# A change to a kernel

A Trainium2 kernel in raw Bass. Each change is traced through the code before it is run; then its result is given, and at the end why.

## The inputs

From the reference program:

~~~python
D_MODEL = 1024
BATCH = 1
SEQ = 256
DEPTH = 4
GRID_W = 64
CTX_LEN = 256
N_MIXERS = 3
N_CONV_LAYERS = (DEPTH + 2) // 3
N_SSM_LAYERS = (DEPTH + 1) // 3
N_ATTN_LAYERS = DEPTH // 3
DEEPNORM_ALPHA = (2 * DEPTH) ** 0.25
DEEPNORM_BETA = (8 * DEPTH) ** -0.25
LN_EPS = 1e-5
RMS_EPS = 1e-6
CONV_WIDTH = 31
SSM_D_INNER = 2 * D_MODEL
SSM_HEAD_DIM = 64
SSM_HEADS = SSM_D_INNER // SSM_HEAD_DIM
SSM_GROUPS = 8
SSM_HPG = SSM_HEADS // SSM_GROUPS
SSM_STATE = 128
SSM_CONV_WIDTH = 5
SSM_CHUNK = 128
SSM_BC = SSM_GROUPS * SSM_STATE
SSM_XBC = SSM_D_INNER + 2 * SSM_BC
SSM_IN = SSM_D_INNER + SSM_XBC + 2 * SSM_HEADS
ATTN_HEAD_DIM = 64
ATTN_HEADS = D_MODEL // ATTN_HEAD_DIM
ATTN_KV_HEADS = 4
ATTN_Q_PER_KV = ATTN_HEADS // ATTN_KV_HEADS
ATTN_QKV = (ATTN_HEADS + 2 * ATTN_KV_HEADS) * ATTN_HEAD_DIM
ATTN_BLOCK = 128
ROPE_THETA = 10000.0
FFN_HIDDEN = -(-8 * D_MODEL // (3 * 256)) * 256
F32 = jnp.float32
kernel_name = "hybrid_conv_ssd_gqa_diffusion_trunk"
~~~

The reference program's inputs, by name, type and shape:

~~~text
x: float32 [1, 256, 1024]
c: float32 [1, 1024]
ctx: float32 [1, 256, 1024]
c_ctx: float32 [1024]
ada_w: float32 [4, 1024, 6144]
ada_b: float32 [4, 6144]
ln_mix_g: float32 [4, 1024]
ln_mix_b: float32 [4, 1024]
ln_ffn_g: float32 [4, 1024]
ln_ffn_b: float32 [4, 1024]
ffn_w1: float32 [4, 1024, 2816]
ffn_w3: float32 [4, 1024, 2816]
ffn_w2: float32 [4, 2816, 1024]
conv_pw1_w: float32 [2, 1024, 2048]
conv_pw1_b: float32 [2, 2048]
conv_dw_w: float32 [2, 31, 1024]
conv_dw_b: float32 [2, 1024]
conv_norm_g: float32 [2, 1024]
conv_norm_b: float32 [2, 1024]
conv_pw2_w: float32 [2, 1024, 1024]
conv_pw2_b: float32 [2, 1024]
ssm_in_w: float32 [1, 1024, 6208]
ssm_conv_w: float32 [1, 5, 4096]
ssm_conv_b: float32 [1, 4096]
ssm_a_log: float32 [1, 64]
ssm_dt_bias: float32 [1, 64]
ssm_d: float32 [1, 32]
ssm_norm_g: float32 [1, 2048]
ssm_out_w: float32 [1, 2048, 1024]
attn_qkv_w: float32 [1, 1024, 1536]
attn_q_norm: float32 [1, 64]
attn_k_norm: float32 [1, 64]
attn_out_w: float32 [1, 1024, 1024]
~~~

## The kernel

This version passes the check below. Parts that the changes do not touch are left out, as marked.

~~~python
from contextlib import ExitStack
import numpy as np
import concourse.bass as bass
from concourse import mybir
F32 = mybir.dt.float32
F32R = mybir.dt.float32r
ALU = mybir.AluOpType
ACT = mybir.ActivationFunctionType
P = 128
D = 1024
KT = D // P
SEG = 256
N = 2 * SEG
DEPTH = 4
MIX, FFN = 0, 1
# ... lines 16 to 20 left out
FH = -(-8 * D // (3 * 256)) * 256
HT = FH // P
FG = HT // 2
# ... lines 24 to 26 left out
HD = 64
CW = 5
XW = SEG + CW - 1
CH = 128
NC = N // CH
CONV_LAYERS, SSM_LAYER, ATTN_LAYER = (0, 3), 1, 2
UNIT = 8 * P
CHUNKS = 6 * D // N
MIXER_UNITS = {0: 24, 1: 65, 2: 20, 3: 24}
FFN_UNITS = 4 * FG + 2 * FG
def mix_base(L):
    return sum(MIXER_UNITS[i] + FFN_UNITS for i in range(L))
def ffn_base(L):
    return mix_base(L) + MIXER_UNITS[L]
UNITS = ffn_base(DEPTH - 1) + FFN_UNITS
NORMS = [("conv", 0), (MIX, 0), (FFN, 0), (MIX, 1), (FFN, 1), (MIX, 2), (FFN, 2), ("conv", 3), (MIX, 3), (FFN, 3)]
OPERANDS = [((MIX, 0), 8), (("conv", 0), 8), ((FFN, 0), 8), ((MIX, 1), 8), (("ssm", 1), 16), ((FFN, 1), 8), ((MIX, 2), 8),
            (("attn", 2), 8), ((FFN, 2), 8), ((MIX, 3), 8), (("conv", 3), 8), ((FFN, 3), 8)]
X_BASE = {key: sum(n for _, n in OPERANDS[:i]) for i, (key, _) in enumerate(OPERANDS)}
def params():
    at, out = 0, {}
# ... lines 48 to 57 left out
PAR, NPAR = params()
CST = {"ident": 0, "mask_f": 128, "mask_b": 256, "rot": 384, "headmean": 512, "cos": 640, "sin": 896, "sel": 1152}
NCST = 1154
def program(nc, xT, condT, par_d, cst_d, adaw, wstream, out_d, layers=DEPTH):
    root = ExitStack()
    with root:
        def sb(name, shape, dt=F32, scope=root):
            return scope.enter_context(nc.sbuf_tensor(name, shape, dt))
# ... lines 66 to 68 left out
        xh = sb("xh", [P, KT, N], F32R)
        xl = sb("xl", [P, KT, N], F32R)
        raw = sb("raw", [P, 4, UNIT])
        wh = sb("wh", [P, 2, UNIT], F32R)
        wl = sb("wl", [P, 2, UNIT], F32R)
        par = sb("par_sb", [P, NPAR])
        cst = sb("cst_sb", [P, NCST])
# ... lines 76 to 80 left out
        tmp = sb("tmp", [P, 2, N])
        act_tmp = sb("act_tmp", [P, 2, N])
# ... lines 83 to 85 left out
        bank = [root.enter_context(nc.psum_tensor(f"bank{i}", [P, N], F32)) for i in range(8)]
        with ExitStack() as s:
            ada = sb("ada", [P, 2, 4, N], F32, s)
            hidh = sb("hidh", [P, HT * N], F32R, s)
            hidl = sb("hidl", [P, HT * N], F32R, s)
# ... lines 91 to 95 left out
        with ExitStack() as s:
            yall = sb("yall", [P, 16 * N], F32, s)
            with ExitStack() as s2:
# ... lines 99 to 108 left out
                tokq = sb("tokq", [P, 4, NC, 64], F32, s2)
                tg = sb("tg", [P, 4 * NC, 2, HPG], F32, s2)
                pick = sb("pick", [P, 2 * HPG, P], F32, s2)
                sconv = sb("sconv_g", [P, 4, CW + 1], F32, s2)
            with ExitStack() as s2:
# ... lines 114 to 122 stand in the diff
        raw_landed = [sem(f"raw_landed{i}") for i in range(4)]
        hi_ready = sem("hi_ready")
        split_ready = sem("split_ready")
        split_free = sem("split_free")
# ... lines 127 to 136 left out
        x_ready = sem("x_ready")
        ah_ready = sem("ah_ready")
        y_done = sem("y_done")
# ... lines 140 to 188 left out
        qkv_free = sem("qkv_free")
# ... lines 190 to 192 left out
        hsq_ready = sem("hsq_ready")
        hms_done = sem("hms_done")
        hrs_ready = sem("hrs_ready")
        hn_ready = sem("hn_ready")
        rot_done = sem("rot_done")
        rope_done = sem("rope_done")
        q_ready = sem("q_ready")
        sc_done = sem("sc_done")
        mx_ready = sem("mx_ready")
        ex_ready = sem("ex_ready")
        pr_ready = sem("pr_ready")
        ptr_done = sem("ptr_done")
        pt_ready = sem("pt_ready")
        pv_done = sem("pv_done")
        STATES = ((6, 0), (6, 1), (7, 0), (3, 0), (3, 1), (7, 1))
# ... lines 208 to 218 stand in the diff
        def modc(L, m, k, c):
            at = (m * KT + k) * 2 + c
            return mod[:, L % 2, at:at + 1]
        def half(a):
            return a.rearrange("p (s t) -> p s t", s=2)
        def lname(which):
            return ("mix", "ffn")[which]
        used = sum(mix_base(1) if L == 0 else MIXER_UNITS[L] + FFN_UNITS for L in range(layers))
        block = root.enter_context(nc.Block())
        @block.sync
        def _(sp):
            sp.dma_start(par[:, :], par_d).then_inc(par_landed, 16)
# ... lines 231 to 245 left out
            for k in range(KT):
                sp.wait_ge(h_ready, KT * (2 * layers - 1) + k + 1)
                if layers == DEPTH:
                    sp.dma_start(out_d[:, k, :], h[:, k, SEG:N]).then_inc(out_landed, 16)
                else:
                    sp.dma_start(out_d[:, k, :], h[:, k, :]).then_inc(out_landed, 16)
            sp.wait_ge(out_landed, 16 * KT)
# ... lines 253 to 268 stand in the diff
                if used_before is not None:
# ... lines 270 to 289 stand in the diff
                    act.wait_ge(x_ready, X_BASE[which, L] + k + 1)
                    for c in segs(L):
                        t = slice(c * SEG, (c + 1) * SEG)
                        if biased:
                            ins = act.activation(h[:, k, t], h[:, k, t], ACT.Identity, scale=ALPHA,
                                                 bias=gbias[:, k, c:c + 1])
# ... lines 296 to 298 left out
            def norm_scale(kind, L, src):
                li = NORMS.index((kind, L))
                act.preload_act_table_set("natural_log_exp_and_others")
                for m in range(KT):
# ... lines 303 to 305 left out
                    act.activation(act_tmp[:, m % 2, tok(L)], src(m), ACT.Square).then_inc(sq_ready, 1)
                act.wait_ge(sq_used, KT * li + KT)
                act.activation(rs[:, tok(L)], bank[1][:, tok(L)], ACT.Ln, bias=col("eps_ln", 0))
                act.drain()
                act.activation(rs[:, tok(L)], rs[:, tok(L)], ACT.Exp, scale=-0.5).then_inc(rstd_ready, 1)
            def norm_bias(kind, L):
                li = NORMS.index((kind, L))
                for m in range(KT):
                    act.wait_ge(n_ready, KT * li + m + 1)
                    act.activation(h[:, m, tok(L)], h[:, m, tok(L)], ACT.Identity,
                                   bias=col(f"ln_{lname(kind)}_b{L}", m)).then_inc(h_ready, 1)
            def conv_mixer(L):
                j = CONV_LAYERS.index(L)
# ... lines 319 to 325 stand in the diff
                        else:
                            act.wait_ge(split_free, unit_done(mix_base(L) + g * 4 + 3))
                        act.wait_ge(cpair_free[L], g * 2 + p + 1)
# ... lines 329 to 344 stand in the diff
                    load_ada(c0, 0, None)
# ... lines 346 to 356 stand in the diff
                        else:
                            act.wait_ge(split_free, unit_done(ffn_base(L) + g * 4 + 3))
# ... lines 359 to 366 stand in the diff
                if role < 2:
                    act.activation(zs[:, role, :], bank[role][:, :], ACT.Silu).then_inc(proj_read, 1)
                else:
                    r = role - 2
                    act.activation(xraw[:, r, :, 2:2 + SEG], half(bank[r % 2][:, :]), ACT.Copy).then_inc(proj_read, 1)
            def ssm_silu(g, par, r):
                act.wait_ge(conv_done, g * 4 + r + 1)
                act.activation(xc[:, par, r, :], tmp[:, r % 2, :], ACT.Silu).then_inc(xc_ready, 1)
            def ssm_group(it, gg):
                g = it * 2 + gg
                last = isinstance(it, int) and gg == 1
# ... lines 378 to 384 left out
                def unit(r):
                    ssm_project(it * 12 + (5 + 6 * gg + r), r)
                    high_part(base + r, it, 12)
# ... lines 388 to 408 left out
            def ssm_mixer():
# ... lines 410 to 440 left out
                for g in range(GROUPS):
# ... lines 442 to 450 left out
                    act.drain()
                    act.activation(rs[:, :], rs[:, :], ACT.Exp, scale=-0.5).then_inc(grs_ready, 1)
                    if g:
                        high_part(b + 50 + g)
                high_parts(b + 58, b + 67)
            def attn_mixer():
# ... lines 457 to 463 stand in the diff
                        if t < 3:
# ... lines 465 to 498 stand in the diff
                load_ada(0, slot, None)
            act.activation(cond[:, :, 0:2], condraw[:, :, :], ACT.Silu).then_inc(cond_ready, 1)
            with act.Fori(0, CHUNKS - 1) as c:
# ... lines 502 to 504 left out
            for L in range(layers):
# ... lines 506 to 512 left out
                norm_scale(MIX, L, lambda m: h[:, m, tok(L)])
                norm_bias(MIX, L)
                residual(L, FFN)
                ffn(L)
                norm_scale(FFN, L, lambda m: h[:, m, tok(L)])
# ... lines 518 to 524 stand in the diff
                        before(t)
# ... lines 526 to 546 stand in the diff
                    pe.wait_ge(z_ready, KT * li + m + 1)
                    mm = pe.matmul(bank[0][:, tok(L)], meanm[:, :], src(m), start=m == 0, stop=m == KT - 1)
                mm.then_inc(mean_done, 1)
# ... lines 550 to 553 left out
            def ada_rows(c):
                for s in range(2):
# ... lines 556 to 559 left out
                    mm.then_inc(ada_used, 1)
            def ada_columns(c):
                pe.wait_ge(ada_row, c + 1)
                for q in range(4):
                    mm = pe.matmul(bank[5][:, 2 * q:2 * q + 2], adarow[:, q * P:(q + 1) * P],
                                   cst[:, CST["sel"]:CST["sel"] + 2], start=True, stop=True)
                mm.then_inc(ada_col, 1)
            def conv_mixer(L):
                def before(t):
                    if t % 2 == 0:
                        pe.wait_ge(cpair_free[L], g * 2 + t // 2 + 1)
# ... lines 571 to 577 stand in the diff
                out_product(mix_base(L) + 16, L, "conv")
            def ffn(L):
                def before(t):
                    if t % 2 == 0:
                        pe.wait_ge(pair_free[L], g * 2 + t // 2 + 1)
# ... lines 583 to 589 stand in the diff
                        if L + 1 < layers and ku == 2:
                            ada_columns(g + CHUNKS * (L + 1))
                if L + 1 < layers:
                    ada_rows(CHUNKS * (L + 1) + FG)
# ... lines 594 to 600 stand in the diff
                    if s == 1 and L + 1 < layers:
# ... lines 602 to 615 stand in the diff
                n = q + mix_base(SSM_LAYER)
                pe.wait_ge(split_ready, n + 1)
                for k in range(KT):
                    w = slice(k * P, (k + 1) * P)
                    for i, (a, b) in enumerate(((wh, xh), (wl, xh), (wh, xl))):
                        mm = pe.matmul(to[:, :], a[:, slot, w], b[:, k, :], start=k == 0 and i == 0,
                                       stop=k == KT - 1 and i == 2)
                mm.then_inc(split_free, 1)
            ORDER = ((0, 1, 2, 3), (1, 0, 3, 2))
# ... lines 625 to 630 left out
                def unit(r):
                    q = it * 12 + (5 + 6 * gg + r)
                    pe.wait_ge(proj_read, it * 12 + (3 + 6 * gg + r))
                    one_tile(q, (mix_base(SSM_LAYER) + 5 + 6 * gg + r) % 2, bank[r % 2])
# ... lines 635 to 703 left out
            def ssm_mixer():
# ... lines 705 to 727 left out
                def x16(k):
                    a, b = (xh, xl) if k < KT else (x2h, x2l)
                    return a[:, k % KT, :], b[:, k % KT, :]
                def group_square(g):
# ... lines 732 to 734 left out
                    for e in range(2):
                        mm = pe.matmul(bank[4 + g % 2][:, :], meanm[:, :], act_tmp[:, e, :], start=e == 0, stop=e == 1)
                    mm.then_inc(gsq_used, 1)
                group_square(0)
                for s in range(2):
                    for ku in range(8):
                        if s == 0 and ku + 1 < GROUPS:
# ... lines 742 to 811 stand in the diff
            with pe.Fori(0, CHUNKS) as c:
# ... lines 813 to 825 left out
        def _(dve):
# ... lines 827 to 834 left out
            def finish_mod(L):
                dve.drain()
                for m in (1, 4):
                    s = mod[:, L % 2, m * 16:m * 16 + 16]
                    last = dve.tensor_scalar(s, s, 1.0, None, ALU.add)
                if L in CONV_LAYERS:
                    gate = mod[:, L % 2, 32:48].rearrange("p (k c) -> p k c", c=2)
                    b = col(f"pw2_b{CONV_LAYERS.index(L)}", 0, KT)
                    for c in range(2):
                        dve.tensor_tensor(gbias[:, :, c], gate[:, :, c], b, ALU.mult)
                dve.drain()
            def modulate(L, which, k):
                if (which, L) == (MIX, 0):
# ... lines 848 to 861 stand in the diff
                    s, t = divmod(m, 4)
                    if t < 3:
                        dve.wait_ge(y_done, 6 * (2 * L + which) + 3 * s + t + 1)
                    else:
                        dve.wait_ge(split_free, unit_done(n_sweep[s]))
# ... lines 867 to 891 left out
            def conv_mixer(L):
# ... lines 893 to 925 left out
                for m in range(KT):
                    dve.wait_ge(silu_ready, KT * j + m + 1)
                    dve.tensor_copy(xh[:, m, tok(L)], z(m))
                    dve.drain()
                    dve.tensor_tensor(xl[:, m, tok(L)], z(m), xh[:, m, tok(L)].bitcast(F32), ALU.subtract
                                      ).then_inc(x_ready, 1)
            def ffn(L):
                dve.memset(credit[:, 2:3], 0.0).then_inc(pair_free[L], 2)
                with dve.Fori(0, FG) as g:
                    if L + 1 < layers:
                        ada_to_sbuf(g + CHUNKS * (L + 1))
# ... lines 937 to 943 stand in the diff
                        dve.tensor_tensor(hidh[:, at], s, y, ALU.mult).then_inc(pair_free[L], 1)
                        dve.drain()
                        dve.tensor_tensor(hidl[:, at], tmp[:, p, tok(L)], hidh[:, at].bitcast(F32), ALU.subtract
# ... lines 947 to 951 left out
            def ssm_conv(g, r):
                if r == 0:
                    at = PAR["sconv"][0]
# ... lines 955 to 974 left out
            ORDER = ((0, 1, 2, 3), (1, 0, 3, 2))
# ... lines 976 to 979 left out
                def wide(a, n):
                    shape = list(a.shape)
                    return a.unsqueeze(len(shape)).broadcast_to(shape + [n])
# ... lines 983 to 1068 left out
            def ssm_mixer():
# ... lines 1070 to 1128 left out
                for g in range(GROUPS):
# ... lines 1130 to 1136 left out
                    dve.drain()
                    for e in range(2):
                        k = 2 * g + e
                        a, b = (xh, xl) if k < KT else (x2h, x2l)
                        dve.tensor_tensor(b[:, k % KT, :], tmp[:, e, :], a[:, k % KT, :].bitcast(F32), ALU.subtract
                                          ).then_inc(x_ready, 1)
                    dve.memset(credit[:, 2:3], 0.0).then_inc(grs_used, 1)
            def attn_mixer():
                dve.wait_ge(vt_done, 1)
# ... lines 1146 to 1194 stand in the diff
            dve.wait_ge(par_landed, 48)
            with dve.Fori(0, CHUNKS) as c:
# ... lines 1197 to 1222 left out
def head_order():
    heads = [8 * (j // 4) + j % 4 + 4 * e for j in range(8) for e in range(2)]
    return np.concatenate([np.arange(HD) + HD * x for x in heads])
def weight_units(i, layers=DEPTH):
# ... lines 1227 to 1239 left out
    for L in range(layers):
        if L in CONV_LAYERS:
# ... lines 1242 to 1251 left out
            units += [[t[k, m] for k in range(KT)] for m in order]
            sweeps(tiles(i["ssm_out_w"][0]), 8)
# ... lines 1254 to 1260 stand in the diff
                    units.append([t[2 * ku + kk, 4 * g + m] for kk in range(2) for m in range(4)])
            sweeps(tiles(np.asarray(i["attn_out_w"][0])[head_order()]), 4)
        w1, w3 = tiles(i["ffn_w1"][L]), tiles(i["ffn_w3"][L])
        groups(w1, w3, 0, FG)
        sweeps(tiles(i["ffn_w2"][L]), FG)
# ... lines 1266 to 1273 left out
        at, width = PAR[name]
# ... lines 1275 to 1278 left out
    for L in range(DEPTH):
# ... lines 1280 to 1308 left out
    rot = np.zeros((P, P), np.float32)
# ... lines 1310 to 1342 left out
~~~

## The check

Each version is built for the chip and then run in the instruction-level simulator with its race detector on. The run must end, and the outputs must be finite and agree with the reference within bounds. A version can fail by a data race, a semaphore race, a deadlock, NaN or inf, wrong values, a read of memory that it has not written, or a refusal by the build. The simulator fills memory that was never written with NaN and refuses most reads of bytes that still belong to an earlier tile. The race detector takes semaphore waits and drains, with what follows from them, as order. Queue order serves between TensorE's matmuls and transposes, except in the row-tile case below; on another engine it does not order a compute instruction's write after an earlier compute instruction's read, whatever the distance. It also counts as data races, when nothing orders them, two engines on one PSUM bank and 32-partition quadrant, reads included; two matmuls from different row tiles of one tiling mode into one bank and quadrant; and two Pool instructions in which different Q7 cores both read or both write the same 16 partitions, the cores being counted from each operand's start partition. A wait on an engine's compute instruction covers its earlier compute instructions. Most reads of SBUF or PSUM bytes last written under another tensor's name are refused, padding included.

## Change 1, to the kernel above

~~~diff
--- before.py
+++ after.py
@@ -114,9 +114,12 @@
                 x2h = sb("x2h", [P, KT, N], F32R, s2)
                 x2l = sb("x2l", [P, KT, N], F32R, s2)
         with ExitStack() as s:
-            qkv = sb("qkv", [P, 12 * N], F32, s)
+            kv = sb("kv", [P, 4, N], F32, s)
+            q = sb("q", [P, 8 * SEG], F32, s)
             vtok = sb("vtok", [P, NC, 4 * HD], F32, s)
-            qcur = sb("qcur", [P, N], F32, s)
+            qcur = sb("qcur", [P, 2, SEG], F32, s)
+            rtmp = sb("rtmp", [P, 2, 2, N], F32, s)
+            prob = sb("prob", [P, 4, N], F32, s)
             pT = sb("pT", [P, 2, N], F32, s)
             rsh = sb("rsh", [P, 2, N], F32, s)
             asm_ = sb("attn_small", [P, 4, 4], F32, s)
@@ -208,11 +211,20 @@
         def unit_done(n):
             return 2 + n + 1
         def segs(L):
-            return (1,) if L == DEPTH - 1 else (0, 1)
+            return (0, 1) if L < ATTN_LAYER else (1,)
+        def first(L):
+            return segs(L)[0] * SEG
         def tok(L):
-            return slice(SEG if L == DEPTH - 1 else 0, N)
-        def first(L):
-            return SEG if L == DEPTH - 1 else 0
+            return slice(first(L), N)
+        WIDE = ffn_base(ATTN_LAYER)
+        def ring(n):
+            return 2 if n < WIDE else 4
+        def split_slot(n):
+            u = (n - WIDE) % 4
+            if n < WIDE or u < 2:
+                return wh[:, n % 2, :], wl[:, n % 2, :]
+            at = HT * SEG + (u - 2) * UNIT
+            return hidh[:, at:at + UNIT], hidl[:, at:at + UNIT]
         def col(name, k, width=1):
             at = PAR[name][0]
             return par[:, at + k:at + k + width]
@@ -253,16 +265,18 @@
         @block.gpsimd
         def _(pool):
             pool.memset(credit[:, 0:1], 0.0).then_inc(split_free, 2)
-            def low_part(n, slot):
-                pool.wait_ge(hi_ready, n + 1)
-                pool.tensor_tensor(wl[:, slot % 2, :], raw[:, slot, :], wh[:, slot % 2, :].bitcast(F32),
-                                   ALU.subtract).then_inc(split_ready, 1)
-            whole = used - used % 4
-            with pool.Fori(0, whole // 4) as i:
-                for slot in range(4):
-                    low_part(i * 4 + slot, slot)
-            for n in range(whole, used):
-                low_part(n, n % 4)
+            def low_part(base, g=0):
+                hi, lo = split_slot(base)
+                pool.wait_ge(hi_ready, g * 4 + base + 1)
+                pool.tensor_tensor(lo, raw[:, base % 4, :], hi.bitcast(F32), ALU.subtract).then_inc(split_ready, 1)
+            for a, b in ((0, min(WIDE, used)), (WIDE, used)):
+                if b - a >= 8:
+                    with pool.Fori(0, (b - a) // 4) as i:
+                        for c in range(4):
+                            low_part(a + c, i)
+                    a += (b - a) // 4 * 4
+                for n in range(a, b):
+                    low_part(n)
         @block.scalar
         def _(act):
             def load_ada(c, slot, used_before):
@@ -270,20 +284,21 @@
                     act.wait_ge(ada_used, used_before)
                 act.dma_start(ada[:, slot, :, :], adaw[c, :, slot * 4:slot * 4 + 4, :]).then_inc(ada_landed[slot], 16)
             def high_part(base, g=0, stride=4):
-                slot, ring = base % 4, base % 2
+                hi, _ = split_slot(base)
                 n = g * stride + base
-                act.wait_ge(raw_landed[slot], g * (4 * stride) + 16 * (base // 4 + 1))
-                act.wait_ge(split_free, n + 1)
-                act.activation(wh[:, ring, :], raw[:, slot, :], ACT.Copy).then_inc(hi_ready, 1)
+                act.wait_ge(raw_landed[base % 4], g * (4 * stride) + 16 * (base // 4 + 1))
+                act.wait_ge(split_free, n + (3 - ring(base)))
+                act.activation(hi, raw[:, base % 4, :], ACT.Copy).then_inc(hi_ready, 1)
             def high_parts(a, b):
                 b = min(b, used)
-                if b - a >= 8:
-                    with act.Fori(0, (b - a) // 4) as i:
-                        for c in range(4):
-                            high_part(a + c, i)
-                    a += (b - a) // 4 * 4
-                for n in range(a, b):
-                    high_part(n)
+                for a, b in ((a, min(b, WIDE)), (max(a, WIDE), b)):
+                    if b - a >= 8:
+                        with act.Fori(0, (b - a) // 4) as i:
+                            for c in range(4):
+                                high_part(a + c, i)
+                        a += (b - a) // 4 * 4
+                    for n in range(a, b):
+                        high_part(n)
             def residual(L, which):
                 biased = which == MIX and L in CONV_LAYERS
                 for k in range(KT):
@@ -319,7 +334,7 @@
                 act.preload_act_table_set("sigmoid_and_others")
                 with act.Fori(0, 4) as g:
                     for c in range(3):
-                        high_part(mix_base(L) + 2 + c, g)
+                        high_part(mix_base(L) + ring(mix_base(L)) + c, g)
                     for p in range(2):
                         if p == 0:
                             act.wait_ge(cpair_done[L], g + 1)
@@ -329,16 +344,17 @@
                         act.activation(act_tmp[:, p, tok(L)], bank[2 * p + 1][:, tok(L)], ACT.Sigmoid,
                                        bias=par[:, bass.ds(g * 2 + (PAR[f"pw1_b{j}"][0] + KT + p), 1)]
                                        ).then_inc(cgate_done[L], 1)
-                    high_part(mix_base(L) + 5, g)
+                    high_part(mix_base(L) + ring(mix_base(L)) + 3, g)
                 norm_scale("conv", L, lambda m: cz[:, m * N + first(L):(m + 1) * N])
                 act.preload_act_table_set("silu_and_others")
                 for m in range(KT):
                     act.wait_ge(n_ready, KT * NORMS.index(("conv", L)) + m + 1)
                     z = cz[:, m * N + first(L):(m + 1) * N]
                     act.activation(z, z, ACT.Silu, bias=col(f"cn_b{j}", m)).then_inc(silu_ready, 1)
-                high_parts(mix_base(L) + 18, mix_base(L) + 26)
+                high_parts(mix_base(L) + 16 + ring(mix_base(L)), ffn_base(L) + ring(ffn_base(L)))
             def ffn(L):
                 act.preload_act_table_set("silu_and_others")
+                lead = ring(ffn_base(L))
                 if L + 1 < layers:
                     c0 = CHUNKS * (L + 1)
                     act.wait_ge(x_ready, X_BASE[FFN, L] + 1)
@@ -346,11 +362,11 @@
                     load_ada(c0, 1, None)
                 with act.Fori(0, FG) as g:
                     for c in range(2):
-                        high_part(ffn_base(L) + 2 + c, g)
+                        high_part(ffn_base(L) + lead + c, g)
                     if L + 1 < layers:
                         load_ada(g + (c0 + 1), 0, g * 2 + (2 * c0 + 1))
                         load_ada(g + (c0 + 1), 1, g * 2 + (2 * c0 + 2))
-                    high_part(ffn_base(L) + 4, g)
+                    high_part(ffn_base(L) + lead + 2, g)
                     for p in range(2):
                         if p == 0:
                             act.wait_ge(pair_done[L], g + 1)
@@ -359,8 +375,8 @@
                         act.wait_ge(pair_free[L], g * 2 + p + 1)
                         act.activation(act_tmp[:, p, tok(L)], bank[2 * p][:, tok(L)], ACT.Silu
                                        ).then_inc(gate_done[L], 1)
-                    high_part(ffn_base(L) + 5, g)
-                high_parts(ffn_base(L) + 4 * FG + 2, ffn_base(L) + FFN_UNITS + 2)
+                    high_part(ffn_base(L) + lead + 3, g)
+                high_parts(ffn_base(L) + 4 * FG + lead, ffn_base(L) + FFN_UNITS + lead)
             def ssm_project(q, role):
                 n = mix_base(SSM_LAYER) + q
                 act.wait_ge(split_free, unit_done(n))
@@ -457,7 +473,7 @@
                 b = mix_base(ATTN_LAYER)
                 act.preload_act_table_set("natural_log_exp_and_others")
                 act.activation(credit[:, 3:4], col("one", 0), ACT.Copy).then_inc(qkv_free, 4)
-                with act.Fori(0, 3) as g:
+                def copy_out(g, i, to):
                     for c in range(3):
                         high_part(b + 2 + c, g)
                     for t in range(4):
@@ -465,34 +481,40 @@
                             act.wait_ge(qkv_done, g * 3 + t + 1)
                         else:
                             act.wait_ge(split_free, unit_done(b + g * 4 + 3))
-                        act.activation(qkv[:, bass.ds(g * (4 * N) + t * N, N)], bank[t][:, :], ACT.Copy
-                                       ).then_inc(qkv_free, 1)
+                        dst, src = to(i, t)
+                        act.activation(dst, src, ACT.Copy).then_inc(qkv_free, 1)
                     high_part(b + 5, g)
-                with act.Fori(0, 5) as it:
+                copy_out(0, 0, lambda i, t: (kv[:, t, :], bank[t][:, :]))
+                with act.Fori(0, 2) as i:
+                    copy_out(i + 1, i, lambda i, t: (q[:, bass.ds(i * (4 * SEG) + t * SEG, SEG)], bank[t][:, SEG:N]))
+                def head_scales(c0, src):
                     for e in range(2):
-                        act.activation(act_tmp[:, e, :], qkv[:, bass.ds(it * (2 * N) + e * N, N)], ACT.Square
-                                       ).then_inc(hsq_ready, 1)
+                        act.activation(act_tmp[:, e, :], src(e), ACT.Square).then_inc(hsq_ready, 1)
                     for e in range(2):
-                        act.wait_ge(hms_done, it * 2 + e + 1)
+                        act.wait_ge(hms_done, c0 + e + 1)
                         act.activation(rsh[:, e, :], bank[4 + e][:, :], ACT.Ln, bias=col("eps_rms", 0))
                     act.drain()
                     for e in range(2):
                         act.activation(rsh[:, e, :], rsh[:, e, :], ACT.Exp, scale=-0.5).then_inc(hrs_ready, 1)
-                    act.wait_ge(hn_ready, it * 2 + 2)
-                with act.Fori(0, 8) as j:
-                    for s in range(9):
-                        if s < 8:
-                            keys = SEG if s % 4 < 2 else N
-                            act.wait_ge(mx_ready, j * 8 + s + 1)
-                            act.activation(act_tmp[:, s % 2, 0:keys], bank[s % 2][:, 0:keys], ACT.Exp, scale=0.125,
-                                           bias=asm_[:, s % 4, 1:2], accum_out=asm_[:, s % 4, 2:3]).then_inc(ex_ready, 1)
-                        if s >= 1:
-                            u = s - 1
-                            keys = SEG if u % 4 < 2 else N
-                            act.wait_ge(ptr_done, j * 8 + u + 1)
-                            act.activation(pT[:, u % 2, 0:keys], bank[2 + u % 2][:, 0:keys], ACT.Copy
-                                           ).then_inc(pt_ready, 1)
-                high_parts(b + 14, b + 22)
+                    act.wait_ge(hn_ready, c0 + 2)
+                head_scales(0, lambda e: kv[:, 2 + e, :])
+                with act.Fori(0, 2) as i:
+                    head_scales(i * 2 + 2, lambda e: q[:, bass.ds(i * (4 * SEG) + e * N, N)])
+                def numerators(t, s):
+                    act.wait_ge(mx_ready, t + 1)
+                    act.activation(prob[:, s % 4, :], bank[s % 4][:, :], ACT.Exp, scale=0.125,
+                                   bias=asm_[:, s % 4, 1:2], accum_out=asm_[:, s % 4, 2:3]).then_inc(ex_ready, 1)
+                def steps(it, last):
+                    for s in range(8):
+                        if not (last and s == 7):
+                            numerators(it * 8 + s + 1, s + 1)
+                        act.wait_ge(ptr_done, it * 8 + s + 1)
+                        act.activation(pT[:, s % 2, :], bank[4 + s % 2][:, :], ACT.Copy).then_inc(pt_ready, 1)
+                numerators(0, 0)
+                with act.Fori(0, 3) as it:
+                    steps(it, False)
+                steps(3, True)
+                high_parts(b + 14, ffn_base(ATTN_LAYER) + ring(ffn_base(ATTN_LAYER)))
             act.wait_ge(par_landed, 48)
             act.wait_ge(cleared, 1)
             for slot in range(2):
@@ -518,7 +540,8 @@
                 norm_bias(FFN, L)
         @block.tensor
         def _(pe):
-            def four_tiles(n, slot, xk, banks, L, start, last=False, tile_done=(), before=None):
+            def four_tiles(n, like, xk, banks, cols, start, last=False, tile_done=(), before=None):
+                whi, wlo = split_slot(like)
                 pe.wait_ge(split_ready, n + 1)
                 for t in range(4):
                     if before is not None:
@@ -526,21 +549,22 @@
                     for kk in range(2):
                         w = slice((kk * 4 + t) * P, (kk * 4 + t + 1) * P)
                         hi, lo = xk[kk]
-                        for i, (a, b) in enumerate(((wh, hi), (wl, hi), (wh, lo))):
-                            mm = pe.matmul(banks[t][:, tok(L)], a[:, slot, w], b, start=start and kk == 0 and i == 0,
+                        for i, (a, b) in enumerate(((whi, hi), (wlo, hi), (whi, lo))):
+                            mm = pe.matmul(banks[t][:, cols], a[:, w], b, start=start and kk == 0 and i == 0,
                                            stop=last and kk == 1 and i == 2)
                     if t == 3:
                         mm.then_inc(split_free, 1)
                     elif last and tile_done and tile_done[t] is not None:
                         mm.then_inc(tile_done[t], 1)
-            def x_tiles(L, ku):
-                return [(xh[:, 2 * ku + kk, tok(L)], xl[:, 2 * ku + kk, tok(L)]) for kk in range(2)]
+            def x_tiles(cols, ku):
+                return [(xh[:, 2 * ku + kk, cols], xl[:, 2 * ku + kk, cols]) for kk in range(2)]
             def out_product(n0, L, operand):
                 for s in range(2):
                     for ku in range(4):
                         n = n0 + 4 * s + ku
-                        pe.wait_ge(x_ready, X_BASE[operand, L] + 2 * ku + 2)
-                        four_tiles(n, n % 2, x_tiles(L, ku), bank[4 * s:4 * s + 4], L, ku == 0, ku == 3, [y_done] * 3)
+                        pe.wait_ge(x_ready, X_BASE[operand, L] + (KT if operand == "attn" else 2 * ku + 2))
+                        four_tiles(n, n, x_tiles(tok(L), ku), bank[4 * s:4 * s + 4], tok(L), ku == 0, ku == 3,
+                                   [y_done] * 3)
             def norm_sums(kind, L, src):
                 li = NORMS.index((kind, L))
                 for m in range(KT):
@@ -571,7 +595,7 @@
                 with pe.Fori(0, 4) as g:
                     for ku in range(4):
                         pe.wait_ge(x_ready, X_BASE[MIX, L] + 2 * ku + 2)
-                        four_tiles(g * 4 + (mix_base(L) + ku), (mix_base(L) + ku) % 2, x_tiles(L, ku), bank[0:4], L,
+                        four_tiles(g * 4 + (mix_base(L) + ku), mix_base(L) + ku, x_tiles(tok(L), ku), bank[0:4], tok(L),
                                    ku == 0, ku == 3, [None, cpair_done[L], None], before if ku == 0 else None)
                 pe.wait_ge(cpair_free[L], 2 + KT)
                 norm_sums("conv", L, lambda m: cz[:, m * N + first(L):(m + 1) * N])
@@ -583,7 +607,7 @@
                 with pe.Fori(0, FG) as g:
                     for ku in range(4):
                         pe.wait_ge(x_ready, X_BASE[FFN, L] + 2 * ku + 2)
-                        four_tiles(g * 4 + (ffn_base(L) + ku), (ffn_base(L) + ku) % 2, x_tiles(L, ku), bank[0:4], L,
+                        four_tiles(g * 4 + (ffn_base(L) + ku), ffn_base(L) + ku, x_tiles(tok(L), ku), bank[0:4], tok(L),
                                    ku == 0, ku == 3, [None, pair_done[L], None], before if ku == 0 else None)
                         if L + 1 < layers and ku == 1:
                             ada_rows(g + CHUNKS * (L + 1))
@@ -594,7 +618,7 @@
                     ada_columns(CHUNKS * (L + 1) + FG)
                 n0 = ffn_base(L) + 4 * FG
                 def hid(k):
-                    at = bass.ds(k * N + first(L), N - first(L))
+                    at = bass.ds(k * (N - first(L)), N - first(L))
                     return hidh[:, at], hidl[:, at]
                 pe.wait_ge(pair_free[L], 2 + HT)
                 for s in range(2):
@@ -602,14 +626,15 @@
                         pe.wait_ge(mod_ready, CHUNKS * (L + 2))
                     banks = bank[4 * s:4 * s + 4]
                     def unit(ku, j, start, last):
-                        four_tiles(n0 + FG * s + ku, (n0 + FG * s + j) % 2, [hid(ku * 2), hid(ku * 2 + 1)], banks, L,
+                        four_tiles(n0 + FG * s + ku, n0 + FG * s + j, [hid(ku * 2), hid(ku * 2 + 1)], banks, tok(L),
                                    start, last, [y_done] * 3)
                     pe.wait_ge(hid_ready[L], HT - 2)
                     unit(0, 0, True, False)
-                    with pe.Fori(0, (FG - 3) // 2) as i:
-                        unit(i * 2 + 1, 1, False, False)
-                        unit(i * 2 + 2, 0, False, False)
-                    unit(FG - 2, FG - 2, False, False)
+                    with pe.Fori(0, (FG - 3) // 4) as i:
+                        for j in range(1, 5):
+                            unit(i * 4 + j, j, False, False)
+                    for j in range(1 + (FG - 3) // 4 * 4, FG - 1):
+                        unit(j, j, False, False)
                     pe.wait_ge(hid_ready[L], HT)
                     unit(FG - 1, FG - 1, False, True)
             def one_tile(q, slot, to):
@@ -742,70 +767,76 @@
                             group_square(ku + 1)
                         pe.wait_ge(x_ready, X_BASE["ssm", SSM_LAYER] + 2 * ku + 2)
                         n = n0 + 8 * s + ku
-                        four_tiles(n, n % 2, [x16(2 * ku), x16(2 * ku + 1)], bank[4 * s:4 * s + 4], SSM_LAYER, ku == 0,
+                        four_tiles(n, n, [x16(2 * ku), x16(2 * ku + 1)], bank[4 * s:4 * s + 4], tok(SSM_LAYER), ku == 0,
                                    ku == 7, [y_done] * 3)
             def attn_mixer():
                 L = ATTN_LAYER
                 b = mix_base(L)
-                def before(t):
-                    pe.wait_ge(qkv_free, g * 4 + t + 1)
-                with pe.Fori(0, 3) as g:
+                def group(g, cols):
+                    def before(t):
+                        pe.wait_ge(qkv_free, g * 4 + t + 1)
                     for ku in range(4):
                         pe.wait_ge(x_ready, X_BASE[MIX, L] + 2 * ku + 2)
-                        four_tiles(g * 4 + (b + ku), (b + ku) % 2, x_tiles(L, ku), bank[0:4], L, ku == 0, ku == 3,
+                        four_tiles(g * 4 + (b + ku), b + ku, x_tiles(cols, ku), bank[0:4], cols, ku == 0, ku == 3,
                                    [qkv_done] * 3, before if ku == 0 else None)
+                group(0, slice(0, N))
+                with pe.Fori(0, 2) as i:
+                    group(i + 1, slice(SEG, N))
                 pe.wait_ge(qkv_free, 16)
                 for c in range(NC):
                     for t in range(2):
                         at = (c % 2) * 2 * P + t * P
-                        mm = pe.transpose(bank[6 + c // 2][:, at:at + P],
-                                          qkv[:, (10 + t) * N + c * CH:(10 + t) * N + (c + 1) * CH], cst[:, 0:P])
+                        mm = pe.transpose(bank[6 + c // 2][:, at:at + P], kv[:, t, c * CH:(c + 1) * CH], cst[:, 0:P])
                 mm.then_inc(vt_done, 1)
                 pe.wait_ge(vt_read, 1)
-                with pe.Fori(0, 5) as it:
+                def head_products(c0, rotated, cols):
                     for e in range(2):
-                        pe.wait_ge(hsq_ready, it * 2 + e + 1)
+                        pe.wait_ge(hsq_ready, c0 + e + 1)
                         pe.matmul(bank[4 + e][:, :], cst[:, CST["headmean"]:CST["headmean"] + P], act_tmp[:, e, :],
                                   start=True, stop=True).then_inc(hms_done, 1)
                     for e in range(2):
-                        pe.wait_ge(hn_ready, it * 2 + e + 1)
-                        pe.matmul(bank[6 + e][:, 0:SEG], cst[:, CST["rot"]:CST["rot"] + P],
-                                  qkv[:, bass.ds(it * (2 * N) + (e * N + SEG), SEG)], start=True, stop=True
-                                  ).then_inc(rot_done, 1)
-                pe.wait_ge(rope_done, 10)
-                def heads(j, kv):
-                    pe.wait_ge(q_ready, j + 1)
-                    for s in range(10):
+                        pe.wait_ge(hn_ready, c0 + e + 1)
+                        pe.matmul(bank[6 + e][:, cols], cst[:, CST["rot"]:CST["rot"] + P], rotated(e),
+                                  start=True, stop=True).then_inc(rot_done, 1)
+                head_products(0, lambda e: kv[:, 2 + e, SEG:N], slice(SEG, N))
+                with pe.Fori(0, 2) as i:
+                    head_products(i * 2 + 2, lambda e: q[:, bass.ds(i * (4 * SEG) + e * N, N)], slice(0, N))
+                pe.wait_ge(rope_done, 6)
+                def scores(it, s):
+                    a, e, qt = s // 4, s // 2 % 2, s % 2
+                    rows = slice(64 * e, 64 * e + 64)
+                    if s % 4 == 0:
+                        pe.wait_ge(q_ready, it * 2 + a + 1)
+                    pe.matmul(bank[s % 4][:, :], qcur[rows, a, qt * CH:(qt + 1) * CH], kv[rows, 2 + a, :],
+                              start=True, stop=True).then_inc(sc_done, 1)
+                def steps(it, last):
+                    for s in range(9):
+                        t = it * 8 + s
+                        if s < 8 and not (last and s >= 5):
+                            if s:
+                                pe.wait_ge(ex_ready, t)
+                            scores(it + (s + 3) // 8, (s + 3) % 8)
                         if s < 8:
-                            e, qt = divmod(s, 4)
-                            keys = SEG if qt < 2 else N
-                            rows = slice(64 * e, 64 * e + 64)
-                            if s >= 2:
-                                pe.wait_ge(ex_ready, j * 8 + s - 1)
-                            pe.matmul(bank[s % 2][:, 0:keys], qcur[rows, qt * CH:(qt + 1) * CH],
-                                      qkv[rows, kv * N:kv * N + keys], start=True, stop=True).then_inc(sc_done, 1)
-                        if 1 <= s < 9:
-                            u = s - 1
-                            pe.wait_ge(pr_ready, j * 8 + u + 1)
-                            if u >= 2:
-                                pe.wait_ge(pt_ready, j * 8 + u - 1)
-                            for c in range(2 if u % 4 < 2 else 4):
-                                mm = pe.transpose(bank[2 + u % 2][:, c * CH:(c + 1) * CH],
-                                                  act_tmp[:, u % 2, c * CH:(c + 1) * CH], cst[:, 0:P])
+                            pe.wait_ge(pr_ready, t + 1)
+                            for c in range(NC):
+                                mm = pe.transpose(bank[4 + s % 2][:, c * CH:(c + 1) * CH],
+                                                  prob[:, s % 4, c * CH:(c + 1) * CH], cst[:, 0:P])
                             mm.then_inc(ptr_done, 1)
-                        if s >= 2:
-                            u = s - 2
-                            e, qt = divmod(u, 4)
-                            v = slice((2 * kv + e) * HD, (2 * kv + e + 1) * HD)
-                            pe.wait_ge(pt_ready, j * 8 + u + 1)
-                            nc_ = 2 if qt < 2 else 4
-                            for c in range(nc_):
-                                mm = pe.matmul(bank[4][64 * e:64 * e + 64, qt * CH:(qt + 1) * CH], vtok[:, c, v],
-                                               pT[:, u % 2, c * CH:(c + 1) * CH], start=c == 0, stop=c == nc_ - 1)
+                        if s:
+                            a, e, qt = (s - 1) // 4, (s - 1) // 2 % 2, (s - 1) % 2
+                            v = slice((2 * a + e) * HD, (2 * a + e + 1) * HD)
+                            if (s - 1) % 4 == 0:
+                                pe.wait_ge(x_ready, it * 2 + (X_BASE["attn", L] + a - 1))
+                            pe.wait_ge(pt_ready, t)
+                            for c in range(NC):
+                                mm = pe.matmul(bank[6 + a][64 * e:64 * e + 64, qt * CH:(qt + 1) * CH], vtok[:, c, v],
+                                               pT[:, (s - 1) % 2, c * CH:(c + 1) * CH], start=c == 0, stop=c == NC - 1)
                             mm.then_inc(pv_done, 1)
-                for kv in range(2):
-                    with pe.Fori(0, 4) as r:
-                        heads(r + 4 * kv, kv)
+                for s in range(3):
+                    scores(0, s)
+                with pe.Fori(0, 3) as it:
+                    steps(it, False)
+                steps(3, True)
                 out_product(b + 12, L, "attn")
             pe.wait_ge(cond_ready, 1)
             pe.wait_ge(par_landed, 48)
@@ -848,14 +879,16 @@
                     dve.wait_ge(h_landed, 16)
                 else:
                     dve.wait_ge(h_ready, KT * (2 * L + which - 1) + k + 1)
-                for c in segs(L):
+                both = (which, L) == (MIX, ATTN_LAYER)
+                for c in (0, 1) if both else segs(L):
                     t = slice(c * SEG, (c + 1) * SEG)
                     sc, sh = modc(L, 3 * which + 1, k, c), modc(L, 3 * which, k, c)
                     dve.tensor_scalar(xh[:, k, t], h[:, k, t], sc, sh, ALU.mult, ALU.add)
                     dve.tensor_scalar(tmp[:, k % 2, t], h[:, k, t], sc, sh, ALU.mult, ALU.add)
                 dve.drain()
-                dve.tensor_tensor(xl[:, k, tok(L)], tmp[:, k % 2, tok(L)], xh[:, k, tok(L)].bitcast(F32),
-                                  ALU.subtract).then_inc(x_ready, 1)
+                t = slice(0, N) if both else tok(L)
+                dve.tensor_tensor(xl[:, k, t], tmp[:, k % 2, t], xh[:, k, t].bitcast(F32), ALU.subtract
+                                  ).then_inc(x_ready, 1)
             def residual_sum(L, which, n_sweep):
                 dve.wait_ge(ah_ready, KT * (2 * L + which) + KT)
                 for m in range(KT):
@@ -937,7 +970,7 @@
                         ada_to_mod(g + CHUNKS * (L + 1), g, L + 1)
                     for p in range(2):
                         m = g * 2 + p
-                        at = bass.ds(m * N + first(L), N - first(L))
+                        at = bass.ds(m * (N - first(L)), N - first(L))
                         s, y = act_tmp[:, p, tok(L)], bank[2 * p + 1][:, tok(L)]
                         dve.wait_ge(gate_done[L], m + 1)
                         dve.tensor_tensor(tmp[:, p, tok(L)], s, y, ALU.mult)
@@ -1146,49 +1179,70 @@
                 for b in range(2):
                     ins = dve.tensor_copy(vtok[:, 2 * b:2 * b + 2, :], bank[6 + b][:, :].rearrange("p (c f) -> p c f", c=2))
                 ins.then_inc(vt_read, 1)
-                cos, sin = (cst[:, CST[n]:CST[n] + SEG] for n in ("cos", "sin"))
-                with dve.Fori(0, 5) as it:
+                cos, sin = (cst[:, CST[n]:CST[n] + SEG].unsqueeze(1) for n in ("cos", "sin"))
+                def rotary(c0, gain, src, blocks):
+                    t = slice(N - blocks * SEG, N)
+                    wide = lambda a: a.rearrange("p (b t) -> p b t", b=blocks)
+                    c, s_ = (a.broadcast_to([P, blocks, SEG]) for a in (cos, sin))
                     for e in range(2):
-                        x = qkv[:, bass.ds(it * (2 * N) + e * N, N)]
-                        dve.wait_ge(hrs_ready, it * 2 + e + 1)
-                        dve.scalar_tensor_tensor(x, x, par[:, bass.ds(it * 2 + (PAR["qk_g"][0] + e), 1)], rsh[:, e, :],
-                                                 ALU.mult, ALU.mult).then_inc(hn_ready, 1)
+                        dve.wait_ge(hrs_ready, c0 + e + 1)
+                        x = src(e, 0)
+                        dve.scalar_tensor_tensor(x, x, gain, rsh[:, e, :], ALU.mult, ALU.mult).then_inc(hn_ready, 1)
                     dve.drain()
                     for e in range(2):
-                        x = qkv[:, bass.ds(it * (2 * N) + (e * N + SEG), SEG)]
-                        dve.wait_ge(rot_done, it * 2 + e + 1)
-                        dve.tensor_tensor(tmp[:, e, 0:SEG], x, cos, ALU.mult)
-                        dve.tensor_tensor(tmp[:, e, SEG:N], bank[6 + e][:, 0:SEG], sin, ALU.mult)
+                        dve.wait_ge(rot_done, c0 + e + 1)
+                        dve.tensor_tensor(wide(rtmp[:, e, 0, t]), wide(src(e, t.start)), c, ALU.mult)
+                        dve.tensor_tensor(wide(rtmp[:, e, 1, t]), wide(bank[6 + e][:, t]), s_, ALU.mult)
                     dve.drain()
                     for e in range(2):
-                        x = qkv[:, bass.ds(it * (2 * N) + (e * N + SEG), SEG)]
-                        dve.tensor_tensor(x, tmp[:, e, 0:SEG], tmp[:, e, SEG:N], ALU.add).then_inc(rope_done, 1)
-                dve.drain()
-                with dve.Fori(0, 8) as j:
-                    dve.tensor_copy(qcur[:, :], qkv[:, bass.ds(j * N + 2 * N, N)]).then_inc(q_ready, 1)
-                    for s in range(9):
-                        if s < 8:
-                            keys = SEG if s % 4 < 2 else N
-                            a = asm_[:, s % 4, :]
-                            dve.wait_ge(sc_done, j * 8 + s + 1)
-                            dve.tensor_reduce(a[:, 0:1], bank[s % 2][:, 0:keys], mybir.AxisListType.X, ALU.max)
-                            dve.drain()
-                            dve.tensor_scalar(a[:, 1:2], a[:, 0:1], -0.125, None, ALU.mult).then_inc(mx_ready, 1)
-                        if s >= 1:
-                            u = s - 1
-                            keys = SEG if u % 4 < 2 else N
-                            a = asm_[:, u % 4, :]
-                            dve.wait_ge(ex_ready, j * 8 + u + 1)
-                            dve.reciprocal(a[:, 3:4], a[:, 2:3])
-                            dve.drain()
-                            dve.tensor_scalar(act_tmp[:, u % 2, 0:keys], act_tmp[:, u % 2, 0:keys], a[:, 3:4], None,
-                                              ALU.mult).then_inc(pr_ready, 1)
-                    dve.wait_ge(pv_done, j * 8 + 8)
-                    dve.tensor_copy(tmp[:, 0, :], bank[4][:, :])
-                    dve.tensor_copy(xh[:, bass.ds(j, 1), :], bank[4][:, :].unsqueeze(1))
+                        dve.tensor_tensor(src(e, t.start), rtmp[:, e, 0, t], rtmp[:, e, 1, t], ALU.add
+                                          ).then_inc(rope_done, 1)
+                rotary(0, col("qk_g", 0), lambda e, at: kv[:, 2 + e, at:N], 1)
+                with dve.Fori(0, 2) as i:
+                    rotary(i * 2 + 2, col("qk_g", 2), lambda e, at: q[:, bass.ds(i * (4 * SEG) + (e * N + at), N - at)], 2)
+                dve.drain()
+                def next_q(it, a):
+                    dve.tensor_copy(qcur[:, a, :], q[:, bass.ds(it * SEG + 4 * a * SEG, SEG)]).then_inc(q_ready, 1)
+                def maximum(t, s):
+                    m = asm_[:, s % 4, :]
+                    dve.wait_ge(sc_done, t + 1)
+                    dve.tensor_reduce(m[:, 0:1], bank[s % 4][:, :], mybir.AxisListType.X, ALU.max)
                     dve.drain()
-                    dve.tensor_tensor(xl[:, bass.ds(j, 1), :], tmp[:, 0:1, :], xh[:, bass.ds(j, 1), :].bitcast(F32),
+                    dve.tensor_scalar(m[:, 1:2], m[:, 0:1], -0.125, None, ALU.mult).then_inc(mx_ready, 1)
+                def probabilities(t, s):
+                    m = asm_[:, s % 4, :]
+                    dve.wait_ge(ex_ready, t + 1)
+                    dve.reciprocal(m[:, 3:4], m[:, 2:3])
+                    dve.drain()
+                    dve.tensor_scalar(prob[:, s % 4, :], prob[:, s % 4, :], m[:, 3:4], None, ALU.mult
+                                      ).then_inc(pr_ready, 1)
+                def output(it, a):
+                    dve.wait_ge(pv_done, it * 8 + 4 * a + 4)
+                    k = bass.ds(it + 4 * a, 1)
+                    dve.tensor_copy(tmp[:, a, SEG:N], bank[6 + a][:, 0:SEG])
+                    dve.tensor_copy(xh[:, k, SEG:N], bank[6 + a][:, 0:SEG].unsqueeze(1))
+                    dve.drain()
+                    dve.tensor_tensor(xl[:, k, SEG:N], tmp[:, a:a + 1, SEG:N], xh[:, k, SEG:N].bitcast(F32),
                                       ALU.subtract).then_inc(x_ready, 1)
+                def steps(it, last):
+                    for s in range(8):
+                        if s in (3, 7) and not last:
+                            next_q(it + 1, s // 4)
+                        if not (last and s >= 6):
+                            maximum(it * 8 + s + 2, s + 2)
+                        if not (last and s == 7):
+                            probabilities(it * 8 + s + 1, s + 1)
+                        if s == 5:
+                            output(it, 0)
+                    output(it, 1)
+                next_q(0, 0)
+                next_q(0, 1)
+                maximum(0, 0)
+                maximum(1, 1)
+                probabilities(0, 0)
+                with dve.Fori(0, 3) as it:
+                    steps(it, False)
+                steps(3, True)
             dve.memset(cond[:, :, :], 0.0).then_inc(cleared, 1)
             dve.memset(meanm[:, :], 1.0 / D)
             dve.drain()
@@ -1254,7 +1308,7 @@
         if L == ATTN_LAYER:
             w = np.asarray(i["attn_qkv_w"][0])
             kv = HD * 4
-            w = np.concatenate([w[:, D:D + kv], w[:, :D][:, head_order()], w[:, D + kv:]], axis=1)
+            w = np.concatenate([w[:, D + kv:], w[:, D:D + kv], w[:, :D][:, head_order()]], axis=1)
             t = tiles(w)
             for g in range(3):
                 for ku in range(4):
~~~

### Trace

1. Diff in order.
 - Buffers: `qkv` becomes `kv` [4,N] and `q` [8*SEG]. `qcur` is now [2,SEG]; `rtmp` and `prob` are new.
 - `segs/first/tok` narrow layer 2 to its second segment. `WIDE`, `ring`, `split_slot` give a four-deep ring of split weights from `ffn_base(2)`, with two slots in `wh/wl` and two in the upper half of `hidh/hidl`.
 - Pool `low_part` and ACT `high_part/high_parts` use `split_slot`; the `split_free` wait becomes `n + (3 - ring(base))`.
 - ACT conv and ffn prefetch offsets use `ring`.
 - ACT attention: `copy_out`, `head_scales`, `numerators`, `steps`.
 - PE: `four_tiles` takes `like` and `cols`; hidden stride is `N - first(L)`; the sweep loop steps by four; attention uses score banks 0-3, transpose banks 4-5 and output banks 6-7.
 - DVE: `modulate` covers both halves for attention; `rotary`, `next_q`, `maximum`, `probabilities`, `output`.
 - Host: the qkv weight columns are reordered to v, k, q.

2. Space and aliases. The attention scope holds kv 8 KiB, q 8, vtok 4, qcur 2, rtmp 8, prob 8, pT 4, rsh 4, about 46 KiB. The ffn scope holds ada 16 KiB plus hidh and hidl at 44 KiB each (HT = 22). So no space pressure comes from here. If scopes start at one address, `hidh` slot u=2 (offset 16+22 = 38 KiB) lies over `pT`, and u=3 over `rsh`. Both are written before they are read under the new name; ordering is taken up in step 5.

3. Numbers for the ring. FG = 11, FFN_UNITS = 44+22 = 66. mix_base(1) = 90, mix_base(2) = 90+65+66 = 221, WIDE = 221+20 = 241. `split_free` starts at 2 (`pool.memset(...).then_inc(split_free, 2)`), and each unit adds 1, so unit n done means `split_free >= n+3`, as `unit_done` states.
 - Ring 2: slot of n was last used by n-2, so n+1 is needed; `3 - 2 = 1` gives n+1.
 - Ring 4 in steady state: last used by n-4, so n-1 is needed; `3 - 4 = -1` gives n-1.
 Both steady cases agree.

4. Does the formula hold at the seam? `split_slot(241)`: u = 0, so `wh[:, 241 % 2, :]` = `wh[:, 1]`. Its previous occupant is unit 239, since `n < WIDE` also returns `wh[:, n % 2, :]`. Overwriting it needs unit 239 done, `split_free >= 242`. `high_part(241)` waits `241 - 1 = 240`, which covers only unit 237. Likewise unit 242 goes to `wh[:, 0]`, last held by 240, needing 243, and waits 241 (unit 238).

5. Could another wait of ACT close it? The units 241-244 come from `high_parts(b + 14, ffn_base(ATTN_LAYER) + ring(...))` = `high_parts(235, 245)`, split into 235..240 and 241..244. Both are shorter than 8, so they run straight. `high_part(240)` waits `split_free >= 241`, unit 238 done. Next on ACT is `high_part(241)`: `raw_landed[1]`, then `split_free >= 240`, already met. Then `act.activation(hi, ...)` writes `wh[:, 1]`. Its `raw_landed` wait concerns raw slot 1, last used by unit 237. The SP refill lines are left out, but reusing that raw slot needs only the split of 237, and the four-deep raw ring gives no printed reason to wait for 239's matmuls. Nothing between `high_part(240)` and `high_part(241)` waits on PE.
 Unit 239 on PE is out-product unit b+18 (s=1, ku=2). It reads `whi = wh[:, 1]` in its `four_tiles`, following unit 238 on the same queue. ACT knows only that 238 finished, so this read and ACT's write are unordered. Pool's read of `wh[:, 1]` for 239's low part is not covered by those waits either. After `hi_ready`, Pool's `low_part(241)` also writes `wl[:, 1]`, which unit 239 reads. Slots u=2 and u=3 are better: 243 waits 242 (unit 239 done), which covers the PE reads of `pT`; `rsh` was finished by the rotary.

6. Remaining places. Scores: `scores(t+3)` writes bank (t+3)%4, last read by exp t-1; `pe.wait_ge(ex_ready, t)` covers it. At s=0 the wait is skipped, but PE has already waited `pr_ready >= t`, and DVE raised it after its own `ex_ready >= t`. Closed. Each score bank keeps one row half (banks 0,1 with e=0, banks 2,3 with e=1), so no row tiles mix there.

7. `prob[s%4]`: exp t+1 overwrites step t-3, whose transposes ended before `ptr_done >= t`, already waited by ACT. `pT`: the copy of step t waits `ptr_done >= t+1`; the PV of t-2 precedes that transpose on PE. Banks 4/5: the transpose of t follows PE's wait `pt_ready >= t-1` in the preceding step.

8. `qcur`: `next_q(it+1, 0)` at s=3 follows `maximum` of step 4, so scores 0-3 are complete; at s=7, step 8 of the sequence is not needed, since step 7's maximum ran at s=5. `q_ready` counts 2, 3, 4 match `it*2 + a + 1`. Output banks: PV of it=1, a=0 waits X_BASE+1, raised by `output(0, 0)`; a=1 waits X_BASE+2. `pv_done` 4 and 8 match. DVE's `output(it,0)` at s=5 waits a PV that PE issues at its s=4, so no cycle appears.

9. Rotary: the in-place adds on kv and q follow `rot_done`; `rtmp` is separated by `dve.drain()`; the matmul into bank 6 of the next pair waits `hn_ready`, raised after the earlier bank reads. `qkv_free` reaches 4+12 = 16, as waited.

10. FFN sweep: (11-3)//4 = 2 loops cover j = 1..8, then 9, then 10; the period of four matches `split_slot`. Layers 0 and 1 keep ring 2 and the full width, so the units before 241 retain their distances.

11. Weighing: attention's new pipeline holds together in the printed waits. The fault lies at the change from two to four slots: units 241 and 242 reuse `wh/wl` slots whose occupants are two units back, while the wait allows for four. The missing order exists on every schedule, so the race detector should report it whatever the timing; wrong weights would be only a possible consequence. The forecast is a data race on `wh` (and `wl`) between ACT or Pool and the attention out-product's last matmuls.

Verdict before the run: it fails with a data race (chance of passing: 5 in 100).

### Result

The version failed with a data race.

~~~text
RaceCondition: Single-core race (core 0)
WRITE(wh) without proper synchronization with prior op READ(wh) which is Pool instruction #305, but this WRITE is only synchronized with Pool instructions through #304.
Prior Instruction I-149 :  PL TensorTensor wait:S[hi_ready]>=R[Pool_tmp_146] out=[dt.float32r@wl_set+1024:[[2048, 128], [1, 1024]]] in=[dt.float32@raw_set+3072:[[4096, 128], [1, 1024]], dt.float32@wh_set+1024:[[2048, 128], [1, 1024]]] op=AluOpType.subtract  update:S[split_ready]++1
Current Instruction I-1648 : ACT Activation wait:S[split_free]>=240 out=[dt.float32r@wh_set+1024:[[2048, 128], [1, 1024]]] in=[dt.float32@raw_set+1024:[[4096, 128], [1, 1024]], 0, 1, 0] func=ActivationFunctionType.Copy  update:S[hi_ready]++1
~~~

## Trying a fix

Step 4 found it. I-1648 is ACT's unit 241: `raw_set+1024`, `wh_set+1024`, `split_free` 240. I-149 is Pool's slot-3 `low_part`, instance #305, unit 239 reading `wh[:, 1]`. Units 241 and 242 need n + 1, because their slots' previous occupants lie two units back.

~~~diff
--- before.py
+++ after.py
@@ -288,5 +288,5 @@
                 n = g * stride + base
                 act.wait_ge(raw_landed[base % 4], g * (4 * stride) + 16 * (base // 4 + 1))
-                act.wait_ge(split_free, n + (3 - ring(base)))
+                act.wait_ge(split_free, n + (1 if base < WIDE + 2 else -1))
                 act.activation(hi, raw[:, base % 4, :], ACT.Copy).then_inc(hi_ready, 1)
             def high_parts(a, b):
~~~

Units 241 and 242 now wait for 242 and 243, the ends of units 239 and 240, which also cover Pool's reads. Both are out-product units already split, so no cycle arises; from 243 on the count is n - 1 as before. In `high_part`, bases 241 and 242 occur only in straight code. The remaining risk is a hidden second fault, likely in how left-out buffers of layer 3 share bytes with the upper half of `hidh` and `hidl`. Chance of passing: 82 in 100.

The patched version passed the check.

The pass confirms that the waits of units 241 and 242 were the fault; the patched version was not run on a chip. The patch cures it and adds no more order than the two slots need: ACT's copy of unit 241 now follows the matmuls of unit 239, and its copy of unit 242 those of unit 240, while the four-deep ring keeps `n - 1` from 243 on. A second function beside `ring`, giving the distance to the slot's previous unit, would serve as well.

## Why change 1 failed

The deciding rule, from the check, is that waits and drains must order a read before the write that reuses its slot; two engines' queues give no such order. Before the change, `act.wait_ge(split_free, n + 1)` protected both units. The Trainium skill's architecture page calls unsynchronised access to the same memory a real hazard, so on a chip unit 239 could be given wrong weights if ACT gets ahead (inferred, not run).

The trace in hindsight. Step 4 decided it, with the distance at the seam worked out for both units, and step 5 named the very read reported: "Pool's read of `wh[:, 1]` for 239's low part is not covered by those waits either". Step 11 puts the PE reads in front, while the detector reported Pool's read; both were unordered. Step 2's overlay is conditional on scopes starting at one address, and step 5's raw refill rests on left-out lines; neither decides the case. The pass of the patched version, with only the wait changed, bears out steps 6 to 10 on the attention pipeline, the rotary and the sweep as far as the simulator goes.

To carry over. When a ring deepens partway through a kernel, compute the reuse distance for each first unit after the switch: slots inherited from the old ring still have occupants at the old distance. Check the semaphore value each such write waits for against that occupant.
